# A change to a kernel

A Trainium2 kernel in raw Bass. Each change is traced through the code before it is run; then its result is given, and at the end why.

## The inputs

From the reference program:

~~~python
D_MODEL = 1024
BATCH = 1
SEQ = 256
DEPTH = 2
A_HEADS = 8
A_HEAD_DIM = 64
A_WIDTH = A_HEADS * A_HEAD_DIM
MOBA_BLOCK = 256
MOBA_TOPK = 3
MOBA_Q_CHUNK = 64
REL_BUCKETS = 32
REL_MAX_DIST = 128
S5_WIDTH = D_MODEL - A_WIDTH
S5_GROUP = 16
S5_GROUPS = S5_WIDTH // S5_GROUP
S5_STATE = 64
C_HEADS = 8
C_HEAD_DIM = D_MODEL // C_HEADS
C_WIDTH = C_HEADS * C_HEAD_DIM
C_CONV = 4
C_CHUNK = 64
D_FF = 4 * D_MODEL
N_EVEN = (DEPTH + 1) // 2
N_ODD = DEPTH // 2
DN_ALPHA = (2 * DEPTH) ** 0.25
DN_BETA = (8 * DEPTH) ** -0.25
LN_EPS = 1e-5
RMS_EPS = 1e-6
L2_EPS = 1e-6
NEG_INF = -1e30
kernel_name = 'moba_s5_gated_deltanet_deepnorm_hybrid'
~~~

The reference program's inputs, by name, type and shape:

~~~text
x: float32 [1, 256, 1024]
rel_table: float32 [32, 8]
ev_w_in: float32 [1, 1024, 2048]
ev_w_out: float32 [1, 1024, 1024]
s5_lambda_re: float32 [1, 32, 64]
s5_lambda_im: float32 [1, 32, 64]
s5_b_re: float32 [1, 32, 64, 16]
s5_b_im: float32 [1, 32, 64, 16]
s5_c_re: float32 [1, 32, 16, 64]
s5_c_im: float32 [1, 32, 16, 64]
s5_d: float32 [1, 512]
s5_log_dt: float32 [1, 32]
s5_w_glu: float32 [1, 512, 512]
s5_b_glu: float32 [1, 512]
od_w_in: float32 [1, 1024, 4112]
od_conv_w: float32 [1, 4, 3072]
od_a_log: float32 [1, 8]
od_dt_bias: float32 [1, 8]
od_norm_w: float32 [1, 128]
od_w_out: float32 [1, 1024, 1024]
ln_mix_g: float32 [2, 1024]
ln_mix_b: float32 [2, 1024]
mlp_w1: float32 [2, 1024, 4096]
mlp_w2: float32 [2, 4096, 1024]
ln_ffn_g: float32 [2, 1024]
ln_ffn_b: float32 [2, 1024]
~~~

## The kernel

This version passes the check below. Parts that the changes do not touch are left out, as marked.

~~~python
import math
from contextlib import ExitStack
import concourse.bass as bass
from concourse import mybir
P = 128
SEQ = 256
DM = 1024
TM = SEQ // P
KC = DM // P
NW = 512
AH, AD = 8, 64
AW = AH * AD
SG, SH, SN = 32, 16, 64
SW = SG * SH
NJ = SG // 2
CH, CD, CONV, CK = 8, 128, 4, 64
# ... lines 17 to 19 left out
LN_EPS, RMS_EPS, L2_EPS = 1e-5, 1e-6, 1e-6
# ... lines 21 to 28 left out
RAW, SPL = 8, 4
EV_IN, EV_OUT, GLU = 0, 16, 20
MLP_A = 26
OD_IN = MLP_A + 8 * FB
OD_OUT = OD_IN + 32
# ... lines 34 to 37 left out
LEVELS = 5
HP = P // 2
C_CH = C_LVL + LEVELS * HP
# ... lines 41 to 45 left out
def build(nc, x, rel_table, ev_w_in, ev_w_out, lam_re, lam_im, b_re, b_im, c_re, c_im, s5_d,
# ... lines 47 to 49 left out
    ALU, ACT, AX = mybir.AluOpType, mybir.ActivationFunctionType, mybir.AxisListType
    MUL, ADD, SUB, MAX = ALU.mult, ALU.add, ALU.subtract, ALU.max
    ctx = ExitStack()
    with ctx:
        def sb(name, shape, dt=f32):
            return ctx.enter_context(nc.sbuf_tensor(name, shape, dt))
        def sem(name):
            return ctx.enter_context(nc.semaphore(name))
# ... lines 58 to 71 left out
        arena = sb("arena", [P, 22000])
        ps = ctx.enter_context(nc.psum_tensor("ps", [P, 8, NW], f32))
        ident = cst[:, C_ID:C_ID + P]
        class Carve:
            def __init__(self):
                self.at = 0
            def __call__(self, *shape, rows=P):
                n = int(math.prod(shape))
                v = arena[0:rows, self.at:self.at + n]
# ... lines 81 to 86 left out
        A = Carve()
# ... lines 88 to 90 left out
        tab33 = A(AH, rows=BUCKETS + 1)
# ... lines 92 to 94 left out
        prow = A(P, rows=104)
# ... lines 96 to 100 left out
        ldt = A(2, rows=NJ)
# ... lines 102 to 118 left out
        A = Carve()
        convT = A(24, SEQ)
        kTd, qTd, vTd = convT[:, 0:8, :], convT[:, 8:16, :], convT[:, 16:24, :]
        gate = A(TM, DM)
        dv, kw, kdec = A(TM, CH, CD), A(TM, CH, CD), A(TM, CH, CD)
        NT, intraT = A(TM, CH, P), A(TM, CH, P)
        TT = A(TM, CH, P)
        T = vTd.rearrange("p a (b c) -> p (a b) c", b=2).rearrange("p (m h) c -> p m h c", m=TM)
        XX = lnp[:, 0, :].rearrange("p (a b c) -> p a b c", a=4, b=4)
        dec = A(2, 4, P)
        SM = A(24, TM, CH)
        sm = [SM[:, i] for i in range(24)]
        (BETA, XG, AXX, E1, W1, LW, DD, EQ, GR, EG, NEGEG, EKD, GC, IK, RK, DINV, SSK, SSQ, RQ, BRK2,
         BRK, CC, BB) = range(23)
        ba_b = sm[BB]
# ... lines 134 to 140 stand in the diff
        wba = sb("wba", [P, KC, 16])
        nw = sb("nw", [P, CD])
        wbh = sb("wbh", [P, KC, 16], f32r)
        wbl = sb("wbl", [P, KC, 16], f32r)
        alog = sb("alog", [P, CH])
        dtb = sb("dtb", [P, CH])
        egl = sb("egl", [P, 4, CH])
        scratch = nc.dram_tensor("bias_rows", [AH, GW], f32, kind="Internal").ap()
        loaded = [sem(f"slab_loaded{i}") for i in range(RAW)]
        hi_ready = sem("hi_ready")
        lo_ready = sem("lo_ready")
        slab_used = sem("slab_used")
        s_x = [sem(f"x_loaded{m}") for m in range(TM)]
        acc_ready = sem("acc_ready")
        s_cst, s_small, s_lnp = sem("consts_loaded"), sem("small_loaded"), sem("lnp_loaded")
        s_bias_in, s_bias_out = sem("bias_rows_stored"), sem("bias_loaded")
        s_out = sem("out_stored")
        s_l1 = sem("layer1_small_loaded")
        s_zero, s_c, c_padded, s_ident = sem("pads_cleared"), sem("c_loaded"), sem("c_padded"), sem("ident_loaded")
        dve_ch, act_ch, pool_ch = sem("dve_chain"), sem("act_chain"), sem("pool_chain")
        xt_ps, xt_hi, xt_lo = sem("xt_in_psum"), sem("xt_hi"), sem("xt_lo")
        ln_var, ln_rstd, ln_done = sem("ln_var"), sem("ln_rstd"), sem("ln_done")
        h_row, ht_ps, ht_hi, ht_lo = sem("h_rows"), sem("ht_in_psum"), sem("ht_hi"), sem("ht_lo")
        g_row, t_ps, t_sb = sem("proj_rows"), sem("projT_in_psum"), sem("projT")
        s_tab, s_prow, s_b, s_wba, wb_split = (
            sem("s_tab"), sem("s_prow"), sem("s_b"), sem("s_wba"), sem("wb_split"))
        tab_ready, phases_ready, rot_ready, rot_done, scan_done = (
            sem("tab_ready"), sem("phases_ready"), sem("rot_ready"), sem("rot_done"), sem("scan_done"))
        unrot_sin, unrot_cos, states_ready, h_relu = (
            sem("unrot_sin"), sem("unrot_cos"), sem("states_ready"), sem("h_relu"))
        t_init, tt_ps, tt_sb, t_first, conv_first = (
            sem("tt_init"), sem("tt_ps"), sem("tt_sb"), sem("t_first"), sem("conv_first"))
        gate_w, s5_dt, s5_ang, s5_mag = (
            sem("gate_w"), sem("s5_dt"), sem("s5_ang"), sem("s5_mag"))
        s5_par, par_ps, prow_ps, bias_ps, bias_row_sb = (
            sem("s5_par"), sem("par_ps"), sem("prow_ps"), sem("bias_ps"), sem("bias_row_sb"))
        params_sb, ph_done, b_padded, b_ps, bT_sb = (
            sem("params_sb"), sem("ph_done"), sem("b_padded"), sem("b_ps"), sem("bT_sb"))
        c_ps, cT_sb, x_ps, y_done, y_sum = (
            sem("c_ps"), sem("cT_sb"), sem("x_ps"), sem("y_done"), sem("y_sum"))
        gelu_hi, gelu_lo, z_ps, z_sig, ssm_rows = (
            sem("gelu_hi"), sem("gelu_lo"), sem("z_ps"), sem("z_sig"), sem("ssm_rows"))
        ssm_hi, ssm_lo, att_sc, att_max, att_exp = (
            sem("ssm_hi"), sem("ssm_lo"), sem("att_sc"), sem("att_max"), sem("att_exp"))
        att_pt_ps, att_pt_sb, att_o, att_rows, conv_done = (
            sem("att_pt_ps"), sem("att_pt_sb"), sem("att_o"), sem("att_rows"), sem("conv_done"))
        sq_done, ss_ps, v_silu, t1_ps, g1_row = (
            sem("sq_done"), sem("ss_ps"), sem("v_silu"), sem("t1_ps"), sem("g1_row"))
        ba_ps, ba_sb, gate_exp, cum_ps, cum_exp = (
            sem("ba_ps"), sem("ba_sb"), sem("gate_exp"), sem("cum_ps"), sem("cum_exp"))
        g_ready, dec_in, dec_ready, norm_in, norm_out = (
            sem("g_ready"), sem("dec_in"), sem("dec_ready"), sem("norm_in"), sem("norm_out"))
        kk_ps, nt_ready, rows_ps, rows_sb, nt_ps = (
            sem("kk_ps"), sem("nt_ready"), sem("rows_ps"), sem("rows_sb"), sem("nt_ps"))
        xx_ready, tx_ps, t_done, wt_ps, wt_sb = (
# ... lines 196 to 204 stand in the diff
        def psq(b, n=1):
            return ps[:, b:b + n, :].rearrange("p a b -> p (a b)")
        def in_slab(w, col, k):
            return w[256 * k:256 * k + 256, col:col + NW].rearrange("(a p) n -> p a n", p=P)
        EV_COLS = [3 * AW, 0, AW, 2 * AW]
        OD_COLS = [DM, DM + NW, 0, NW, 2 * DM, 2 * DM + NW, 3 * DM, 3 * DM + NW]
        def hi(act, s, i=0):
# ... lines 212 to 214 left out
            act.activation(whi[:, s % SPL], raw[:, s % RAW], ACT.Copy).then_inc(hi_ready, 1)
        def lo(dve, s, i=0):
            dve.wait_ge(hi_ready, s + 1 + 8 * i)
            dve.tensor_tensor(wlo[:, s % SPL], raw[:, s % RAW], whi[:, s % SPL].bitcast(f32),
                              SUB).then_inc(lo_ready, 1)
        def row_product(pe, s, m, bank, left, k0, first, last):
            lh, ll = left
            q, rows, o = s % SPL, slice(m * P, m * P + P), ps[:, bank, :]
            for kk in range(2):
                a, b = first and kk == 0, last and kk == 1
                pe.matmul(o, lh[:, k0 + kk, rows], whi[:, q, kk, :], start=a, stop=False)
                pe.matmul(o, lh[:, k0 + kk, rows], wlo[:, q, kk, :], start=False, stop=False)
                ins = pe.matmul(o, ll[:, k0 + kk, rows], whi[:, q, kk, :], start=False, stop=b)
# ... lines 228 to 242 left out
        def xt_transposes(pe, m, banks, src):
            for q, bank in enumerate(banks):
                for j in range(4):
                    c = 4 * q + j
                    ins = pe.transpose(ps[:, bank, j * P:j * P + P], src[:, m, c * P:c * P + P], ident)
                ins.then_inc(xt_ps, 1)
        XT_X, XT_ATT, XT_LN0, XT_LN1, XT_GDN, XT_LN2 = 0, 4, 6, 10, 14, 18
        def xt_upper(act, at, m, banks):
            for q, bank in enumerate(banks):
                act.wait_ge(xt_ps, at + q + 1)
                act.activation(xh[:, 4 * q:4 * q + 4, m * P:m * P + P],
                               ps[:, bank, :].rearrange("p (a b) -> p a b", a=4), ACT.Copy).then_inc(xt_hi, 1)
        def xt_lower(dve, at, m, banks):
            for q, bank in enumerate(banks):
                dve.wait_ge(xt_hi, at + q + 1)
                dve.tensor_tensor(xl[:, 4 * q:4 * q + 4, m * P:m * P + P],
                                  ps[:, bank, :].rearrange("p (a b) -> p a b", a=4),
                                  xh[:, 4 * q:4 * q + 4, m * P:m * P + P].bitcast(f32), SUB).then_inc(xt_lo, 1)
        SUM_END = (GLU + 6, MLP_A + 8 * FB, OD_OUT + 8, MLP_B + 8 * FB)
        LAST_HALF = (2, 2, 4, 2)
        def ln_stats(dve, r, m, chain):
            for j in range(2):
# ... lines 265 to 269 left out
                chain(dve.scalar_tensor_tensor(half, half, ALPHA, ps[:, 2 * m + j, :], MUL, ADD))
# ... lines 271 to 273 left out
            chain(dve.tensor_scalar(lnr[:, m:m + 1], lnm[:, m, 1:2], LN_EPS, None, ADD))
            dve.reciprocal(lnr[:, m:m + 1], lnr[:, m:m + 1]).then_inc(ln_var, 1)
        def ln_sqrt(act, r, m):
            act.wait_ge(ln_var, 2 * r + m + 1)
            act.activation(lnr[:, m:m + 1], lnr[:, m:m + 1], ACT.Sqrt).then_inc(ln_rstd, 1)
        def ln_apply(dve, r, m, chain):
# ... lines 280 to 284 left out
            dve.scalar_tensor_tensor(xrow[:, m, :], xrow[:, m, :], lnr[:, m:m + 1], lnp[:, 1, :],
                                     MUL, ADD).then_inc(ln_done, 1)
        def norm_act(act, r, at, s0):
# ... lines 288 to 290 left out
            xt_upper(act, at, 0, (4, 5))
            ln_sqrt(act, r, 1)
            xt_upper(act, at + 2, 1, (6, 7))
        def norm_dve(dve, r, at, chain):
# ... lines 295 to 297 left out
            xt_lower(dve, at, 0, (4, 5))
            ln_apply(dve, r, 1, chain)
            xt_lower(dve, at + 2, 1, (6, 7))
        def norm_pe(pe, r, at, m):
            pe.wait_ge(ln_done, TM * r + m + 1)
            xt_transposes(pe, m, (4 + 2 * m, 5 + 2 * m), xrow)
            pe.wait_ge(xt_lo, at + 2 * m + 2)
        @block.sync
        def _(sp):
# ... lines 307 to 342 left out
            for n in range(2):
                for k in range(4):
                    load(OD_OUT + 4 * n + k, in_slab(od_w_out[0], n * NW, k))
# ... lines 346 to 352 left out
            def chain(ins):
                n[0] += 1
                ins.then_inc(s, 1)
                eng.wait_ge(s, n[0])
# ... lines 357 to 364 left out
        def _(pool):
# ... lines 366 to 369 left out
            pool.sem_inc(s_zero, 1)
# ... lines 371 to 377 left out
            def tables(q):
                j, t = 2 * q, q % 2
                fine = [v[:, j:j + 2, 0:16].unsqueeze(2).to_broadcast([P, 2, 16, 16]) for v in (cost, sint)]
                rough = [v[:, j:j + 2, 16:32].unsqueeze(3).to_broadcast([P, 2, 16, 16]) for v in (cost, sint)]
# ... lines 382 to 392 left out
                pool.tensor_tensor(ts_, ts_, tt, ADD).then_inc(tab_ready, 1)
# ... lines 394 to 409 left out
            for s in range(MLP_A, MLP_A + 4):
                lo(pool, s)
            with pool.Fori(0, FB) as j:
                squares(0, j)
            for s in range(OD_IN, OD_IN + 4):
                lo(pool, s)
            for b in range(4):
                pool.wait_ge(nt_ready, b + 1)
                pair = cst[:, C_PAIR:C_PAIR + P].unsqueeze(1).to_broadcast([P, 4, P])
                chain(pool.tensor_tensor(tile4(TT, b), tile4(NT, b), pair, MUL))
                pool.tensor_tensor(tile4(TT, b), tile4(TT, b), ident.unsqueeze(1).to_broadcast([P, 4, P]),
                                   ADD).then_inc(t_init, 1)
            pool.wait_ge(g1_row, TM * 8)
            for m in range(TM):
# ... lines 424 to 429 stand in the diff
                squares(1, j)
        @block.scalar
        def _(act):
            chain = chained(act, act_ch)
            act.dma_start(ldt, log_dt[0].rearrange("(j g) -> j g", g=2)).then_inc(s_small, 16)
# ... lines 435 to 449 left out
            act.dma_start(alog[:, :], a_log.to_broadcast([P, CH])).then_inc(s_l1, 16)
            act.dma_start(dtb[:, :], dt_bias.to_broadcast([P, CH])).then_inc(s_l1, 16)
            act.dma_start(nw[:, :], norm_w.to_broadcast([P, CD])).then_inc(s_l1, 16)
# ... lines 453 to 459 left out
            for m in range(TM):
                xt_upper(act, XT_X + 2 * m, m, (4 + 2 * m, 5 + 2 * m))
# ... lines 462 to 475 left out
            def rows_out(g, dst):
                for m in range(TM):
                    act.wait_ge(slab_used, EV_IN + 4 * g + 4)
                    act.activation(dst[:, m, :], ps[:, 4 + m, :], ACT.Copy).then_inc(g_row, 1)
            def transposed_out(g, dst, scale):
                act.wait_ge(t_ps, g + 1)
                act.activation(dst.rearrange("p a b -> p (a b)"), psq(2, 2), ACT.Copy,
# ... lines 483 to 491 left out
            act.activation(wbh[:, :, :], wba[:, :, :], ACT.Copy).then_inc(wb_split, 1)
# ... lines 493 to 504 left out
            for h in range(AH):
# ... lines 506 to 517 left out
                act.activation(att_pt, ps[:, 5, 0:GW], ACT.Copy).then_inc(att_pt_sb, 1)
            for m in range(TM):
                xt_upper(act, XT_ATT + m, m, (4 + m,))
            for c in range(4):
                act.wait_ge(y_sum, c + 1)
                chain(act.activation(yT[:, c, :], yT[:, c, :], ACT.Gelu_apprx_tanh))
                act.activation(fh[:, c, :], yT[:, c, :], ACT.Copy).then_inc(gelu_hi, 1)
# ... lines 525 to 530 left out
            for c in range(4):
                act.wait_ge(ssm_rows, c + 1)
                act.activation(xh[:, 4 + c, :], yT[:, c, :], ACT.Copy).then_inc(ssm_hi, 1)
            for s in range(GLU + 4, GLU + 6):
                hi(act, s)
            def lnp_load(g, b):
                for k, w in enumerate((g, b)):
                    act.dma_start(lnp[:, k, :], w.unsqueeze(0).to_broadcast([P, DM])).then_inc(s_lnp, 16)
# ... lines 539 to 547 left out
            def ht_upper(layer, i=0, j0=0):
                for q in range(2):
                    act.wait_ge(ht_ps, 2 * (FB * layer + j0) + q + 1 + 2 * i)
                    act.activation(fh[:, 2 * q:2 * q + 2, :],
                                   ps[:, 6 + q, :].rearrange("p (a b) -> p a b", a=2),
                                   ACT.Copy).then_inc(ht_hi, 1)
# ... lines 554 to 569 left out
            def conv_last_tap(g):
                act.wait_ge(t1_ps, g + 1)
                c0 = OD_COLS[g] // P
                for c in range(4):
                    i = 24 * (CONV - 1) + c0 + c
                    ins = act.activation(convT[:, 4 * g + c, :], ps[:, 2 + c // 2, (c % 2) * SEQ:(c % 2) * SEQ + SEQ],
                                         ACT.Copy, scale=params[:, i:i + 1])
                ins.then_inc(conv_first, 1)
            def conv_silu(g):
# ... lines 579 to 581 left out
                if g < 4:
# ... lines 583 to 585 left out
                    act.activation(sqT, v, ACT.Square).then_inc(sq_done, 1)
                else:
                    ins.then_inc(v_silu, 1)
            def od_rows_out(g):
# ... lines 590 to 592 left out
                for m in range(TM):
                    act.wait_ge(slab_used, OD_IN + 4 * g + 4)
                    if g < 6:
                        act.activation(stage[:, g % 2, m, :], ps[:, b + m, :], ACT.Copy).then_inc(g1_row, 1)
                    else:
                        act.activation(gate[:, m, (g - 6) * NW:(g - 5) * NW], ps[:, b + m, :],
                                       ACT.Silu).then_inc(g1_row, 1)
            for g in range(7):
                hi(act, OD_IN + 4 * (g + 1))
                if g == 1:
                    act.wait_ge(ba_sb, 3)
                    act.activation(sm[LW], sm[W1], ACT.Ln).then_inc(gate_exp, 1)
                hi(act, OD_IN + 4 * (g + 1) + 1)
                if 1 <= g <= 6:
# ... lines 607 to 612 stand in the diff
                    act.activation(sm[BETA], ba_b, ACT.Exp, scale=-1.0).then_inc(gate_exp, 1)
                    act.activation(alog[:, :], alog[:, :], ACT.Exp).then_inc(gate_exp, 1)
                    act.wait_ge(ba_sb, 2)
                    act.activation(sm[E1], sm[AXX], ACT.Exp, scale=-1.0).then_inc(gate_exp, 1)
                if g == 1:
                    act.wait_ge(ba_sb, 4)
                    act.activation(sm[EG], sm[GC], ACT.Exp).then_inc(cum_exp, 1)
                    act.activation(egl[:, :, :].rearrange("p a b -> p (a b)"), ps[:, 1, 64:96],
                                   ACT.Exp).then_inc(cum_exp, 1)
# ... lines 622 to 631 stand in the diff
            od_rows_out(7)
            def out_of_bank(b, dst, s):
                act.activation(tile4(dst, b), ps[:, 4 + b, :].rearrange("p (a b) -> p a b", a=4),
                               ACT.Copy).then_inc(s, 1)
            for b in range(4):
                act.wait_ge(tt_ps, b + 1)
                out_of_bank(b, T, t_first)
            for n in range(4, 4 * LEVELS + 4):
                act.wait_ge(tt_ps, n + 1)
                out_of_bank(n % 4, TT, tt_sb)
            for b in range(4):
                act.wait_ge(wt_ps, b + 1)
                out_of_bank(b, WT, wt_sb)
            for s in range(OD_OUT, OD_OUT + 4):
# ... lines 646 to 660 stand in the diff
            for s in range(OD_OUT + 4, OD_OUT + 8):
                hi(act, s)
            norm_act(act, 2, XT_LN2, MLP_B)
            act.wait_ge(ln_done, TM * 3)
            lnp_load(ln_ffn_g[1], ln_ffn_b[1])
# ... lines 666 to 669 left out
        def _(dve):
            chain = chained(dve, dve_ch)
            dve.wait_ge(s5_dt, 1)
            dtb3 = ldt.unsqueeze(2).to_broadcast([NJ, 2, SN])
# ... lines 674 to 678 left out
            chain(dve.tensor_scalar(nn, th, 1 / TWO_PI, ROUND, MUL, ADD))
            chain(dve.tensor_scalar(nn, nn, ROUND, None, SUB))
            chain(dve.scalar_tensor_tensor(rr, nn, -PI_A, th, MUL, ADD))
            chain(dve.scalar_tensor_tensor(rr, nn, -PI_B, rr, MUL, ADD))
            chain(dve.scalar_tensor_tensor(rr, nn, -PI_C, rr, MUL, ADD))
# ... lines 684 to 687 left out
            chain(dve.tensor_tensor(den, den, th, ADD))
            chain(dve.reciprocal(den, den))
# ... lines 690 to 692 left out
            chain(dve.tensor_scalar(ar1, s2, -2.0, 1.0, MUL, ADD))
# ... lines 694 to 698 left out
            chain(dve.tensor_tensor(th, th, s1, ADD))
# ... lines 700 to 705 left out
            chain(dve.tensor_scalar(par16[:, 3, :], rr, ROUND16, ROUND16, ADD, SUB))
# ... lines 707 to 713 left out
            def perp(k):
                return par[:, k, :].unsqueeze(2).to_broadcast([P, NJ, 32])
            tv = cst[:, C_T:C_T + 32].unsqueeze(1).to_broadcast([P, NJ, 32])
            chain(dve.tensor_tensor(ph, perp(3), tv, MUL))
            for step in range(2):
                chain(dve.tensor_scalar(pr, ph, ROUND, ROUND, ADD, SUB))
                chain(dve.tensor_tensor(ph, ph, pr, SUB))
                if step == 0:
                    chain(dve.tensor_tensor(pr, perp(4), tv, MUL))
                    chain(dve.tensor_tensor(ph, ph, pr, ADD))
            dve.sem_inc(ph_done, 1)
            for m in range(TM):
                xt_lower(dve, XT_X + 2 * m, m, (4 + 2 * m, 5 + 2 * m))
            for s in range(0, 4):
                lo(dve, s)
            dve.wait_ge(s_b, 32)
            dve.wait_ge(s_zero, 1)
            def coef(k):
                return par[:, k, :].unsqueeze(2).to_broadcast([P, NJ, SH])
            for r, (b1, b2, op) in enumerate(((bre, bim, SUB), (bim, bre, ADD))):
                dve.tensor_tensor(btmp, coef(1), b1, MUL)
                chain(dve.tensor_tensor(btm2, coef(2), b2, MUL))
                for g in range(2):
                    rows = slice(SN * g, SN * g + SN)
                    ins = dve.tensor_tensor(bpad[rows, r, :, SH * g:SH * g + SH], btmp[rows], btm2[rows], op)
                chain(ins)
            dve.sem_inc(b_padded, 1)
            for s in range(4, 8):
                lo(dve, s)
            dve.wait_ge(b_ps, 1)
            dve.tensor_copy(bT.rearrange("p a b c -> p (a b c)"), psq(2, 2)).then_inc(bT_sb, 1)
            dve.wait_ge(c_ps, 1)
            dve.tensor_copy(cT[:, 0].rearrange("p b c -> p (b c)"), psq(0))
            dve.tensor_scalar(cT[:, 1].rearrange("p b c -> p (b c)"), psq(1), -1.0, None, MUL).then_inc(cT_sb, 1)
# ... lines 748 to 774 left out
            def unrotate(q):
# ... lines 776 to 778 left out
                dve.tensor_tensor(him, him, sim, ADD).then_inc(states_ready, 1)
            def skip_sum(c):
                dve.wait_ge(y_done, 2 * c + 2)
                dve.scalar_tensor_tensor(yT[:, c, :], uT[:, c, :], params[:, 96 + c:97 + c],
                                         ps[:, 6 + c % 2, 0:SEQ], MUL, ADD).then_inc(y_sum, 1)
# ... lines 784 to 824 left out
            for m in range(TM):
                dve.tensor_tensor(stage[:, 1, m, :].rearrange("p (h d) -> p h d", h=AH),
                                  ps[:, 2 + m, :].rearrange("p (h d) -> p h d", h=AH),
                                  att_rs[:, m, :].unsqueeze(2).to_broadcast([P, AH, AD]),
                                  MUL).then_inc(att_rows, 1)
            for m in range(TM):
                xt_lower(dve, XT_ATT + m, m, (4 + m,))
# ... lines 832 to 834 left out
            for s in range(GLU, GLU + 4):
                lo(dve, s)
# ... lines 837 to 842 left out
            for s in range(GLU + 4, GLU + 6):
                lo(dve, s)
# ... lines 845 to 853 left out
            def mlp(base, layer):
                dve.wait_ge(lo_ready, base + 4)
                for k in range(4, 8):
                    lo(dve, base + k)
                with dve.Fori(0, FB - 1) as j:
                    lo(dve, base + 8, j)
                    lo(dve, base + 9, j)
                    ht_lower(layer, j)
                    lo(dve, base + 10, j)
                    lo(dve, base + 11, j)
                    for k in range(12, 16):
                        lo(dve, base + k, j)
# ... lines 866 to 872 left out
            dve.tensor_copy(ba_b, ba[:, :, 0:CH]).then_inc(ba_sb, 1)
            chain(dve.tensor_tensor(sm[XG], ba[:, :, CH:2 * CH],
                                    dtb[:, :].unsqueeze(1).to_broadcast([P, TM, CH]), ADD))
            chain(dve.tensor_scalar(sm[AXX], sm[XG], -1.0, None, MUL))
            dve.tensor_tensor(sm[AXX], sm[AXX], sm[XG], MAX).then_inc(ba_sb, 1)
            def conv(g):
                dve.wait_ge(conv_first, g + 1)
                c0 = OD_COLS[g] // P
                for tap in range(CONV - 2, -1, -1):
                    d = CONV - 1 - tap
                    for c in range(4):
# ... lines 884 to 886 left out
                        ins = dve.scalar_tensor_tensor(o, src, w, o, MUL, ADD)
# ... lines 888 to 890 left out
            def gates_middle():
                dve.wait_ge(gate_exp, 3)
                chain(dve.tensor_scalar(sm[BETA], sm[BETA], 1.0, None, ADD))
                dve.reciprocal(sm[BETA], sm[BETA])
                dve.tensor_scalar(sm[W1], sm[E1], 1.0, None, ADD).then_inc(ba_sb, 1)
# ... lines 896 to 898 left out
                chain(dve.tensor_tensor(sm[DD], sm[DD], sm[EQ], ADD))
                chain(dve.reciprocal(sm[DD], sm[DD]))
                chain(dve.tensor_tensor(sm[E1], sm[E1], sm[DD], MUL))
            def gates_end():
                dve.wait_ge(gate_exp, 4)
                chain(dve.tensor_tensor(sm[LW], sm[LW], sm[EQ], ADD))
                chain(dve.tensor_tensor(sm[E1], sm[E1], sm[LW], MUL))
                chain(dve.scalar_tensor_tensor(sm[GR], sm[XG], 0.0, sm[E1], MAX, ADD))
                dve.scalar_tensor_tensor(sm[GR], sm[GR], -1.0, alog[:, :].unsqueeze(1).to_broadcast([P, TM, CH]),
# ... lines 908 to 913 left out
            def norms():
                dve.wait_ge(ss_ps, 4)
                ss = ps[:, 0, 0:32].rearrange("p (c m) -> p m c", m=TM)
                dve.tensor_scalar(sm[SSK], ss[:, :, 0:CH], L2_EPS, None, ADD)
                chain(dve.tensor_scalar(sm[SSQ], ss[:, :, CH:2 * CH], L2_EPS, None, ADD))
                dve.reciprocal(sm[SSQ], sm[SSQ])
                chain(dve.reciprocal(sm[IK], sm[SSK]))
                dve.tensor_tensor(sm[BRK2], sm[BETA], sm[IK], MUL).then_inc(norm_in, 1)
            for g in range(7):
# ... lines 923 to 928 stand in the diff
                lo(dve, OD_IN + 4 * (g + 1) + 2)
                if g == 1:
                    sums_out()
# ... lines 932 to 938 stand in the diff
                m, h0, base = b // 2, 4 * (b % 2), 3 * (b % 2)
                dve.wait_ge(kk_ps, b + 1)
                if b >= 2:
                    dve.wait_ge(nt_ready, b - 1)
                for h in range(4):
                    ins = dve.scalar_tensor_tensor(dec[:, b % 2, h, :], ps[:, base, h * P:h * P + P],
                                                   sm[GC][:, m, h0 + h:h0 + h + 1], negm, SUB, ADD)
                ins.then_inc(dec_in, 1)
            def decayed(b):
                m, h0, base = b // 2, 4 * (b % 2), 3 * (b % 2)
                dve.wait_ge(dec_ready, b + 1)
                for h in range(4):
                    dve.scalar_tensor_tensor(intraT[:, m, h0 + h, :], ps[:, base + 2, h * P:h * P + P],
                                             sm[RK][:, m, h0 + h:h0 + h + 1], dec[:, b % 2, h, :], MUL, MUL)
                for h in range(4):
                    ins = dve.scalar_tensor_tensor(NT[:, m, h0 + h, :], ps[:, base + 1, h * P:h * P + P],
                                                   sm[BRK2][:, m, h0 + h:h0 + h + 1], dec[:, b % 2, h, :], MUL, MUL)
                ins.then_inc(nt_ready, 1)
            decay_logs(0)
            dve.wait_ge(cum_exp, 3)
            dve.tensor_tensor(sm[BRK], sm[BETA], sm[RK], MUL)
# ... lines 960 to 969 stand in the diff
                dve.wait_ge(rows_ps, 2 * m + 1)
                dve.tensor_tensor(dv[:, m], psq(0, 2).rearrange("p (a b) -> p a b", a=CH),
                                  rowb(sm[DINV], m), MUL).then_inc(rows_sb, 1)
                dve.wait_ge(rows_ps, 2 * m + 2)
                kr = psq(2 + 2 * m, 2).rearrange("p (a b) -> p a b", a=CH)
                dve.tensor_tensor(kw[:, m], kr, rowb(sm[NEGEG], m), MUL)
                dve.tensor_tensor(kdec[:, m], kr, rowb(sm[EKD], m), MUL).then_inc(rows_sb, 1)
            def mask_level(lev):
                c = C_LVL + (lev - 1) * HP
                mask = cst[:, c:c + HP].unsqueeze(1).to_broadcast([P, 4, HP])
                for b in range(4):
                    dve.wait_ge(nt_ps, 4 * lev + b - 3)
                    dve.tensor_tensor(XX[:, b], ps[:, b, 0:SEQ].rearrange("p (a b) -> p a b", a=4), mask,
                                      MUL).then_inc(xx_ready, 1)
            mask_level(1)
            for lev in range(1, LEVELS + 1):
                for b in range(4):
                    dve.wait_ge(tx_ps, 4 * lev + b - 3)
                    t = left(tile4(T, b), lev)
# ... lines 989 to 1036 stand in the diff
            norm_dve(dve, 2, XT_LN2, chain)
            mlp(MLP_B, 1)
            for m in range(TM):
                ln_stats(dve, 3, m, chain)
                ln_apply(dve, 3, m, chain)
        @block.tensor
        def _(pe):
# ... lines 1044 to 1059 left out
            for m in range(TM):
                pe.wait_ge(s_x[m], 16)
                xt_transposes(pe, m, (4 + 2 * m, 5 + 2 * m), xrow)
# ... lines 1063 to 1071 left out
            pe.wait_ge(xt_lo, 4)
# ... lines 1073 to 1090 left out
            def inputs(q):
# ... lines 1092 to 1097 left out
                for jj in range(2):
                    i = 2 * (q % 2) + jj
                    rows = slice(32 * i, 32 * i + 32)
                    for r in range(2):
                        ins = pe.matmul(ps[:, jj, r * SEQ:r * SEQ + SEQ], bT[rows, r, c, :], uT[rows, c, :],
# ... lines 1103 to 1165 left out
            pe.wait_ge(xt_lo, XT_LN0)
# ... lines 1167 to 1230 left out
            for m in range(TM):
                rows = slice(m * P, m * P + P)
                for k in range(KC):
                    o = ps[:, 1, 16 * m:16 * m + 16]
                    pe.matmul(o, xh[:, k, rows], wbh[:, k, :], start=k == 0, stop=False)
                    pe.matmul(o, xh[:, k, rows], wbl[:, k, :], start=False, stop=False)
                    ins = pe.matmul(o, xl[:, k, rows], wbh[:, k, :], start=False, stop=k == KC - 1)
            ins.then_inc(ba_ps, 1)
            def od_project(g, ks):
                b = 4 + 2 * (g % 2)
                if g >= 2 and ks[0] == 0:
                    pe.wait_ge(g1_row, TM * (g - 1))
                for k in ks if g else ():
                    slab_product(pe, OD_IN + 4 * g + k, (b, b + 1), left_x, 2 * k, k == 0, k == 3)
# ... lines 1245 to 1274 left out
            for g in range(7):
                od_project(g, (0, 1))
# ... lines 1277 to 1280 left out
                od_project(g, (2, 3))
                if 2 <= g <= 5:
                    lengths(g - 2)
            def kk_products(b):
                m, h0, base = b // 2, 4 * (b % 2), 3 * (b % 2)
                rows = slice(m * P, m * P + P)
                if b == 0:
                    pe.wait_ge(conv_done, 6)
                    pe.wait_ge(norm_in, 1)
# ... lines 1290 to 1294 left out
                for h in range(4):
                    c = slice(h * P, h * P + P)
                    pe.matmul(ps[:, base, c], sm[GR][:, m, h0 + h:h0 + h + 1].to_broadcast([P, P]), up,
                              start=True, stop=True)
                    pe.matmul(ps[:, base + 1, c], kTd[:, h0 + h, rows], kTd[:, h0 + h, rows], start=True, stop=True)
                    ins = pe.matmul(ps[:, base + 2, c], kTd[:, h0 + h, rows], qTd[:, h0 + h, rows],
                                    start=True, stop=True)
                ins.then_inc(kk_ps, 1)
            def rows_of(src, m, bank):
                for h in range(CH):
# ... lines 1305 to 1312 stand in the diff
            kk_products(3)
            od_project(7, (2,))
            pe.wait_ge(nt_ready, 4)
            pe.wait_ge(v_silu, 2)
            rows_of(vTd, 0, 0)
            rows_of(kTd, 0, 2)
            od_project(7, (3,))
            pe.wait_ge(rows_sb, 1)
            rows_of(vTd, 1, 0)
            rows_of(kTd, 1, 4)
# ... lines 1323 to 1334 left out
            def level_second(lev, b):
                pe.wait_ge(xx_ready, 4 * lev + b - 3)
                if lev > 1:
                    pe.wait_ge(tt_sb, 4 * lev + b - 7)
                for h in range(4):
                    ins = pe.matmul(ps[:, b, SEQ + h * HP:SEQ + h * HP + HP], tile4(TT, b)[:, h, :], XX[:, b, h, :],
                                    start=True, stop=True)
                ins.then_inc(tx_ps, 1)
            for b in range(4):
# ... lines 1344 to 1348 left out
                transposed(TT, b)
            for b in range(4):
                level_first(1, b)
            for lev in range(1, LEVELS + 1):
                for b in range(4):
                    level_second(lev, b)
                for b in range(4):
                    pe.wait_ge(t_done, 4 * lev + b - 3)
                    if lev > 1:
                        pe.wait_ge(tt_sb, 4 * lev + b - 7)
# ... lines 1359 to 1405 stand in the diff
            out_slabs(0, 0)
            pe.wait_ge(o_rows, TM)
            xt_transposes(pe, 1, (4, 5), gate)
            pe.wait_ge(xt_lo, XT_GDN + 4)
            out_slabs(0, 1)
# ... lines 1411 to 1413 left out
def constant_tile():
# ... lines 1415 to 1417 left out
    same = i // CK == j // CK
# ... lines 1419 to 1423 left out
    for lev in range(1, LEVELS + 1):
# ... lines 1425 to 1427 left out
    for n in range(2):
        c[:, C_CH + n * P:C_CH + n * P + P] = i // CK == n
# ... lines 1430 to 1470 left out
~~~

## The check

Each version is built for the chip and then run in the instruction-level simulator with its race detector on. The run must end, and the outputs must be finite and agree with the reference within bounds. A version can fail by a data race, a semaphore race, a deadlock, NaN or inf, wrong values, a read of memory that it has not written, or a refusal by the build. The simulator fills memory that was never written with NaN and refuses most reads of bytes that still belong to an earlier tile. The race detector takes semaphore waits and drains, with what follows from them, as order. Queue order serves between TensorE's matmuls and transposes, except in the row-tile case below; on another engine it does not order a compute instruction's write after an earlier compute instruction's read, whatever the distance. It also counts as data races, when nothing orders them, two engines on one PSUM bank and 32-partition quadrant, reads included; two matmuls from different row tiles of one tiling mode into one bank and quadrant; and two Pool instructions in which different Q7 cores both read or both write the same 16 partitions, the cores being counted from each operand's start partition. A wait on an engine's compute instruction covers its earlier compute instructions. Most reads of SBUF or PSUM bytes last written under another tensor's name are refused, padding included.

## Change 1, to the kernel above

~~~diff
--- before.py
+++ after.py
@@ -134,7 +134,7 @@
         WT = T
         vnew = kw
         S = [None, NT[:, 0], NT[:, 1], lnp[:, 1, :].rearrange("p (a b) -> p a b", a=CH)]
-        obuf = XX.rearrange("p a b c -> p (a b c)")
+        obuf = [XX.rearrange("p a b c -> p (a b c)"), kdec[:, 0].rearrange("p a b -> p (a b)")]
         sqT = kdec[:, 0].rearrange("p a b -> p (a b)").rearrange("p (a b) -> p a b", a=4)
         def osq(m):
             return intraT[:, m].rearrange("p a b -> p (a b)")
@@ -196,9 +196,9 @@
             sem("xx_ready"), sem("tx_ps"), sem("t_done"), sem("wt_ps"), sem("wt_sb"))
         v_ps, vnew_done, kv_ps, s_ready, o2_ps = (
             sem("v_ps"), sem("vnew_done"), sem("kv_ps"), sem("s_ready"), sem("o2_ps"))
-        o2_sb, o_sum, o_sq, rms_in, rms_out = (
-            sem("o2_sb"), sem("o_sum"), sem("o_sq"), sem("rms_in"), sem("rms_out"))
-        o_rows = sem("o_rows")
+        o2_sb, o_state, o_sum, o_sq, rms_in, rms_out = (
+            sem("o2_sb"), sem("o_state"), sem("o_sum"), sem("o_sq"), sem("rms_in"), sem("rms_out"))
+        o_rows, s_scaled = sem("o_rows"), sem("states_scaled")
         block = ctx.enter_context(nc.Block())
         def bc(ap, shape):
             return ap.to_broadcast(shape)
@@ -424,6 +424,13 @@
                 g3 = gate[:, m, :].rearrange("p (h d) -> p h d", h=CH)
                 ins = pool.tensor_tensor(g3, g3, nw[:, :].unsqueeze(1).to_broadcast([P, CH, CD]), MUL)
             ins.then_inc(gate_w, 1)
+            for n in (1, 2):
+                for hh in range(2):
+                    heads = slice(4 * hh, 4 * hh + 4)
+                    pool.wait_ge(s_ready, 2 * n + hh - 1)
+                    pool.tensor_tensor(S[n + 1][:, heads, :], S[n][:, heads, :],
+                                       egl[:, n, heads].unsqueeze(2).to_broadcast([P, 4, CD]),
+                                       MUL).then_inc(s_scaled, 1)
             for s in range(MLP_B, MLP_B + 4):
                 lo(pool, s)
             with pool.Fori(0, FB) as j:
@@ -607,6 +614,11 @@
                     conv_last_tap(g - 1)
                 for k in (2, 3):
                     hi(act, OD_IN + 4 * (g + 1) + k)
+                if g == 6:
+                    act.wait_ge(norm_in, 1)
+                    act.activation(sm[RK], sm[IK], ACT.Sqrt).then_inc(norm_out, 1)
+                    act.activation(sm[DINV], sm[SSK], ACT.Sqrt).then_inc(norm_out, 1)
+                    act.activation(sm[RQ], sm[SSQ], ACT.Sqrt).then_inc(norm_out, 1)
                 od_rows_out(g)
                 if g == 0:
                     act.wait_ge(ba_sb, 1)
@@ -622,10 +634,6 @@
                     act.activation(sm[EKD], sm[EKD], ACT.Exp).then_inc(cum_exp, 1)
                 if g >= 1:
                     conv_silu(g - 1)
-            act.wait_ge(norm_in, 1)
-            act.activation(sm[RK], sm[IK], ACT.Sqrt).then_inc(norm_out, 1)
-            act.activation(sm[DINV], sm[SSK], ACT.Sqrt).then_inc(norm_out, 1)
-            act.activation(sm[RQ], sm[SSQ], ACT.Sqrt).then_inc(norm_out, 1)
             for b in range(4):
                 act.wait_ge(dec_in, b + 1)
                 act.activation(dec[:, b % 2], dec[:, b % 2], ACT.Exp).then_inc(dec_ready, 1)
@@ -646,15 +654,12 @@
                 hi(act, s)
             for m in range(TM):
                 act.wait_ge(o2_ps, m + 1)
-                if m:
-                    act.wait_ge(o_rows, m)
-                act.activation(obuf, psq(6, 2), ACT.Copy).then_inc(o2_sb, 1)
+                act.activation(obuf[m], psq(6, 2), ACT.Copy).then_inc(o2_sb, 1)
                 act.wait_ge(o_sum, m + 1)
-                act.activation(osq(m), obuf, ACT.Square).then_inc(o_sq, 1)
+                act.activation(osq(m), obuf[m], ACT.Square).then_inc(o_sq, 1)
                 act.wait_ge(rms_in, m + 1)
                 act.activation(sm[CC][:, m, :], sm[CC][:, m, :], ACT.Sqrt).then_inc(rms_out, 1)
-                if m == 0:
-                    xt_upper(act, XT_GDN, 0, (6, 7))
+            xt_upper(act, XT_GDN, 0, (2, 3))
             act.wait_ge(o_rows, TM)
             lnp_load(ln_mix_g[1], ln_mix_b[1])
             xt_upper(act, XT_GDN + 2, 1, (4, 5))
@@ -923,6 +928,8 @@
                 lo(dve, OD_IN + 4 * (g + 1))
                 if g == 1:
                     gates_end()
+                if g == 6:
+                    norms()
                 lo(dve, OD_IN + 4 * (g + 1) + 1)
                 if g >= 1:
                     conv(g - 1)
@@ -932,7 +939,6 @@
                 lo(dve, OD_IN + 4 * (g + 1) + 3)
                 if g == 0:
                     gates_middle()
-            norms()
             negm = cst[:, C_NEG:C_NEG + P]
             dve.wait_ge(norm_out, 3)
             def decay_logs(b):
@@ -960,10 +966,13 @@
             dve.tensor_tensor(sm[EKD], sm[EKD], sm[RK], MUL)
             dve.tensor_scalar(sm[NEGEG], sm[EG], -1.0, None, MUL)
             chain(dve.tensor_scalar(sm[RQ], sm[RQ], CD ** -0.5, None, MUL))
-            for b in range(4):
-                if b < 3:
-                    decay_logs(b + 1)
-                decayed(b)
+            decay_logs(1)
+            decayed(0)
+            decayed(1)
+            decay_logs(2)
+            decay_logs(3)
+            decayed(2)
+            decayed(3)
             def rowb(v, m):
                 return v[:, m, :].unsqueeze(2).to_broadcast([P, CH, CD])
             for m in range(TM):
@@ -989,48 +998,72 @@
                     dve.tensor_tensor(t, t, half_bank(b, 1, lev), SUB).then_inc(t_done, 1)
                 if lev < LEVELS:
                     mask_level(lev + 1)
-            for s in range(OD_OUT, OD_OUT + 4):
-                lo(dve, s)
-            for n in range(4):
+            def new_values(n):
                 m, rows = n // 2, slice(CK * (n % 2), CK * (n % 2) + CK)
-                if n == 3:
-                    xt_lower(dve, XT_GDN, 0, (6, 7))
-                dve.wait_ge(v_ps, n + 1)
-                dve.tensor_tensor(vnew[rows, m], psq(0, 2)[rows].rearrange("p (a b) -> p a b", a=CH),
-                                  sm[BRK][rows, m, :].unsqueeze(2).to_broadcast([CK, CH, CD]),
-                                  MUL).then_inc(vnew_done, 1)
-                if n < 3:
-                    s4 = S[n + 1]
+                for hh in range(2):
+                    heads = slice(4 * hh, 4 * hh + 4)
+                    dve.wait_ge(v_ps, 2 * n + hh + 1)
+                    dve.tensor_tensor(vnew[rows, m, heads], ps[rows, hh, :].rearrange("p (a b) -> p a b", a=4),
+                                      sm[BRK][rows, m, heads].unsqueeze(2).to_broadcast([CK, 4, CD]),
+                                      MUL).then_inc(vnew_done, 1)
+            def next_state(n):
+                for hh in range(2):
+                    s4 = S[n + 1][:, 4 * hh:4 * hh + 4, :]
+                    kv = ps[:, 2 + hh, :].rearrange("p (a b) -> p a b", a=4)
+                    dve.wait_ge(kv_ps, 2 * n + hh + 1)
                     if n:
-                        chain(dve.tensor_tensor(s4, S[n], egl[:, n, :].unsqueeze(2).to_broadcast([P, CH, CD]), MUL))
-                    dve.wait_ge(kv_ps, n + 1)
-                    kv = psq(2, 2).rearrange("p (a b) -> p a b", a=CH)
-                    if n:
+                        dve.wait_ge(s_scaled, 2 * n + hh - 1)
                         dve.tensor_tensor(s4, s4, kv, ADD).then_inc(s_ready, 1)
                     else:
                         dve.tensor_copy(s4, kv).then_inc(s_ready, 1)
-                if n % 2:
-                    rr_ = slice(0, P) if m else slice(CK, P)
-                    nr = P if m else CK
-                    dve.wait_ge(o2_sb, m + 1)
-                    chain(dve.tensor_tensor(osq(m)[rr_].rearrange("p (a b) -> p a b", a=CH),
-                                            psq(4, 2)[rr_].rearrange("p (a b) -> p a b", a=CH),
-                                            sm[EG][rr_, m, :].unsqueeze(2).to_broadcast([nr, CH, CD]), MUL))
-                    chain(dve.tensor_tensor(obuf[rr_], obuf[rr_], osq(m)[rr_], ADD))
-                    dve.sem_inc(o_sum, 1)
-                    dve.wait_ge(o_sq, m + 1)
-                    cc, rq = sm[CC][:, m, :], sm[RQ][:, m, :]
-                    chain(dve.reduce_sum(cc, osq(m).rearrange("p (a b) -> p a b", a=CH), AX.X))
-                    chain(dve.tensor_tensor(cc, cc, rq, MUL))
-                    chain(dve.tensor_tensor(cc, cc, rq, MUL))
-                    chain(dve.tensor_scalar(cc, cc, 1.0 / CD, RMS_EPS, MUL, ADD))
-                    dve.reciprocal(cc, cc).then_inc(rms_in, 1)
-                    dve.wait_ge(rms_out, m + 1)
-                    chain(dve.tensor_tensor(cc, cc, rq, MUL))
-                    ob3 = obuf.rearrange("p (a b) -> p a b", a=CH)
-                    chain(dve.tensor_tensor(ob3, ob3, cc.unsqueeze(2).to_broadcast([P, CH, CD]), MUL))
-                    dve.wait_ge(gate_w, 1)
-                    dve.tensor_tensor(gate[:, m, :], gate[:, m, :], obuf, MUL).then_inc(o_rows, 1)
+            def out_state_part(m):
+                rr_, nr = (slice(0, P), P) if m else (slice(CK, P), CK)
+                dve.wait_ge(o2_ps, m + 1)
+                dve.tensor_tensor(osq(m)[rr_].rearrange("p (a b) -> p a b", a=CH),
+                                  psq(4, 2)[rr_].rearrange("p (a b) -> p a b", a=CH),
+                                  sm[EG][rr_, m, :].unsqueeze(2).to_broadcast([nr, CH, CD]), MUL).then_inc(o_state, 1)
+            def out_sum(m):
+                rr_ = slice(0, P) if m else slice(CK, P)
+                dve.wait_ge(o_state, m + 1)
+                dve.wait_ge(o2_sb, m + 1)
+                dve.tensor_tensor(obuf[m][rr_], obuf[m][rr_], osq(m)[rr_], ADD).then_inc(o_sum, 1)
+            def out_norm(m):
+                dve.wait_ge(o_sq, m + 1)
+                cc, rq = sm[CC][:, m, :], sm[RQ][:, m, :]
+                chain(dve.reduce_sum(cc, osq(m).rearrange("p (a b) -> p a b", a=CH), AX.X))
+                chain(dve.tensor_tensor(cc, cc, rq, MUL))
+                chain(dve.tensor_tensor(cc, cc, rq, MUL))
+                chain(dve.tensor_scalar(cc, cc, 1.0 / CD, RMS_EPS, MUL, ADD))
+                dve.reciprocal(cc, cc).then_inc(rms_in, 1)
+            def out_gate(m):
+                cc, rq = sm[CC][:, m, :], sm[RQ][:, m, :]
+                ob3 = obuf[m].rearrange("p (a b) -> p a b", a=CH)
+                dve.wait_ge(gate_w, 1)
+                chain(dve.tensor_tensor(gate[:, m, :], gate[:, m, :], obuf[m], MUL))
+                dve.wait_ge(rms_out, m + 1)
+                chain(dve.tensor_tensor(cc, cc, rq, MUL))
+                g3 = gate[:, m, :].rearrange("p (a b) -> p a b", a=CH)
+                dve.tensor_tensor(g3, g3, cc.unsqueeze(2).to_broadcast([P, CH, CD]), MUL).then_inc(o_rows, 1)
+            new_values(0)
+            for s in range(OD_OUT, OD_OUT + 2):
+                lo(dve, s)
+            next_state(0)
+            new_values(1)
+            lo(dve, OD_OUT + 2)
+            next_state(1)
+            out_state_part(0)
+            new_values(2)
+            lo(dve, OD_OUT + 3)
+            next_state(2)
+            out_sum(0)
+            new_values(3)
+            out_norm(0)
+            out_state_part(1)
+            out_sum(1)
+            out_gate(0)
+            out_norm(1)
+            out_gate(1)
+            xt_lower(dve, XT_GDN, 0, (2, 3))
             xt_lower(dve, XT_GDN + 2, 1, (4, 5))
             for s in range(OD_OUT + 4, OD_OUT + 8):
                 lo(dve, s)
@@ -1305,8 +1338,8 @@
                     ins = pe.transpose(ps[:, bank + h // 4, (h % 4) * P:(h % 4) * P + P],
                                        src[:, h, m * P:m * P + P], ident)
                 ins.then_inc(rows_ps, 1)
+            od_project(7, (0,))
             kk_products(0)
-            od_project(7, (0,))
             kk_products(1)
             od_project(7, (1,))
             kk_products(2)
@@ -1359,47 +1392,73 @@
                     transposed(T, b)
                     if lev < LEVELS:
                         level_first(lev + 1, b)
+            def values_inside(n, hh):
+                m, rows = n // 2, slice(CK * (n % 2), CK * (n % 2) + CK)
+                if n:
+                    pe.wait_ge(vnew_done, 2 * n + hh - 1)
+                for k in range(4):
+                    h = 4 * hh + k
+                    ins = pe.matmul(ps[rows, hh, k * P:k * P + P], TT[:, m, h, rows], dv[:, m, h, :],
+                                    start=k == 0 or n == 0, stop=n == 0)
+                if n == 0:
+                    ins.then_inc(v_ps, 1)
+            def values_state(n, hh):
+                m, rows = n // 2, slice(CK * (n % 2), CK * (n % 2) + CK)
+                pe.wait_ge(s_ready, 2 * n + hh - 1)
+                for k in range(4):
+                    h = 4 * hh + k
+                    ins = pe.matmul(ps[rows, hh, k * P:k * P + P], WT[:, m, h, rows], S[n][:, h, :],
+                                    start=False, stop=k == 3)
+                ins.then_inc(v_ps, 1)
+            def query_state(n, hh):
+                rows = slice(CK * (n % 2), CK * (n % 2) + CK)
+                for h in range(4 * hh, 4 * hh + 4):
+                    pe.matmul(ps[rows, 4 + hh, (h % 4) * P:(h % 4) * P + P],
+                              qTd[:, h, CK * n:CK * n + CK], S[n][:, h, :], start=True, stop=True)
+            def key_values(n, hh):
+                m, rows = n // 2, slice(CK * (n % 2), CK * (n % 2) + CK)
+                pe.wait_ge(vnew_done, 2 * n + hh + 1)
+                for h in range(4 * hh, 4 * hh + 4):
+                    ins = pe.matmul(ps[:, 2 + hh, (h % 4) * P:(h % 4) * P + P], kdec[rows, m, h, :],
+                                    vnew[rows, m, h, :], start=True, stop=True)
+                ins.then_inc(kv_ps, 1)
+            def intra_values(m):
+                if m:
+                    pe.wait_ge(o2_sb, m)
+                for h in range(CH):
+                    ins = pe.matmul(ps[:, 6 + h // 4, (h % 4) * P:(h % 4) * P + P], intraT[:, m, h, :],
+                                    vnew[:, m, h, :], start=True, stop=True)
+                ins.then_inc(o2_ps, 1)
+            pe.wait_ge(tt_sb, 4 * LEVELS)
+            for hh in range(2):
+                values_inside(0, hh)
             for b in range(4):
-                pe.wait_ge(tt_sb, 4 * LEVELS - 3 + b)
                 for h in range(4):
                     ins = pe.matmul(ps[:, 4 + b, h * P:h * P + P], tile4(kw, b)[:, h, :], tile4(TT, b)[:, h, :],
                                     start=True, stop=True)
                 ins.then_inc(wt_ps, 1)
             pe.wait_ge(wt_sb, 4)
-            for n in range(4):
-                m, par_ = n // 2, n % 2
-                rows = slice(CK * par_, CK * par_ + CK)
-                for h in range(CH):
-                    o = ps[rows, h // 4, (h % 4) * P:(h % 4) * P + P]
-                    if n and h == 0:
-                        pe.wait_ge(s_ready, n)
-                        pe.wait_ge(vnew_done, n)
-                    ins = pe.matmul(o, TT[:, m, h, rows], dv[:, m, h, :], start=True, stop=n == 0)
-                    if n:
-                        ins = pe.matmul(o, WT[:, m, h, rows], S[n][:, h, :], start=False, stop=True)
-                ins.then_inc(v_ps, 1)
-                if n:
-                    if n == 2:
-                        pe.wait_ge(o_sum, 1)
-                    for h in range(CH):
-                        ins = pe.matmul(ps[rows, 4 + h // 4, (h % 4) * P:(h % 4) * P + P],
-                                        qTd[:, h, CK * n:CK * n + CK], S[n][:, h, :], start=True, stop=True)
-                pe.wait_ge(vnew_done, n + 1)
+            for hh in range(2):
+                key_values(0, hh)
+            for n in range(1, 4):
+                for hh in range(2):
+                    values_inside(n, hh)
+                for hh in range(2):
+                    values_state(n, hh)
+                if n == 2:
+                    pe.wait_ge(o_state, 1)
+                for hh in range(2):
+                    query_state(n, hh)
+                if n < 3:
+                    for hh in range(2):
+                        key_values(n, hh)
                 if n == 3:
-                    pe.wait_ge(xt_lo, XT_GDN + 2)
-                if n < 3:
-                    for h in range(CH):
-                        ins = pe.matmul(ps[:, 2 + h // 4, (h % 4) * P:(h % 4) * P + P], kdec[rows, m, h, :],
-                                        vnew[rows, m, h, :], start=True, stop=True)
-                    ins.then_inc(kv_ps, 1)
-                if n == 2:
-                    pe.wait_ge(o_rows, 1)
-                    xt_transposes(pe, 0, (6, 7), gate)
-                if par_:
-                    for h in range(CH):
-                        ins = pe.matmul(ps[:, 6 + h // 4, (h % 4) * P:(h % 4) * P + P], intraT[:, m, h, :],
-                                        vnew[:, m, h, :], start=True, stop=True)
-                    ins.then_inc(o2_ps, 1)
+                    pe.wait_ge(vnew_done, 8)
+                if n % 2:
+                    intra_values(n // 2)
+            pe.wait_ge(o_rows, 1)
+            xt_transposes(pe, 0, (2, 3), gate)
+            pe.wait_ge(xt_lo, XT_GDN + 2)
             def out_slabs(n, m):
                 four_slabs(pe, OD_OUT + 4 * n, m, [(2 * m + n, 2 * k, k == 0, k == 3) for k in range(4)],
                            left_x, acc_ready)
~~~

### Trace

1. Hunks in order.
- `obuf` becomes a pair: XX and `kdec[:, 0]`.
- Semaphores `o_state` and `s_scaled` are new.
- Pool gains state scaling for n = 1, 2: it writes `S[2]`, `S[3]`, reads `S[n]` and `egl`.
- ACT moves the three norm Sqrts into g == 6, drops the o_rows wait inside the output loop, and evacuates the first transposes from banks 2, 3.
- DVE moves `norms()` to g == 6 and reorders `decay_logs`/`decayed`.
- The DVE recurrence is split into functions: `new_values` and `next_state`, by half heads, and `out_*`.
- PE swaps `od_project(7,(0,))` and `kk_products(0)`.
- The PE recurrence is rewritten. `values_inside(0, hh)` now stands before the kw·TT products, banks 0, 1; keys in 2, 3; query in 4, 5; intra in 6, 7.

2. Moved norms: can they hang? `norms()` waits `ss_ps` 4. PE runs `lengths(g - 2)` for g = 2..5, so the fourth is issued in its g = 5 trip. The squares for conv group 3 come from ACT `conv_silu(3)`, in ACT trip g = 4. Nothing there needs the g = 6 trip of DVE. ACT's `wait_ge(norm_in, 1)` follows its hi calls for slabs 28 to 31 of OD_IN, so DVE's lo calls around `norms()` are fed. It closes. `norms()` reads bank 0, and `kk_products(0)` still waits `norm_in`.

3. PE swap: `od_project(7,(0,))` writes banks 6, 7 (b = 4 + 2·1) after `g1_row` TM·6 = 12; `kk_products(0)` uses banks 0..2 after `conv_done` 6. No shared bank, no circular need.

4. Decay order. `decay_logs(2)` writes `dec[:, 0]`, last read by `decayed(0)`, and waits `nt_ready` 1; `decay_logs(3)` writes `dec[:, 1]` and waits 2, given by `decayed(1)`. Both producers precede on DVE. kk_ps 3 and 4 must come from PE with nt_ready 1 and 2 at most by bank parity; the guarding lines 1290-1294 are left out, but `decayed(0)` and `decayed(1)` are done before these waits. No cycle in the printed lines.

5. Bits in banks 0, 1. For n = 1, hh = 0, `values_inside` has start only at k = 0 on rows 64..127. The Trainium skill's PSUM page says that flag clears the whole bank on the written quadrants, so k = 1..3 find clear bits and overwrite, then `values_state` with start=False adds. For n = 2, rows 0..63 are quadrants 0, 1, likewise. Values hold.

6. Bank turnover. `values_inside(n, hh)` waits `vnew_done` 2n+hh-1: n=1 gives 1, 2; n=3 gives 5, 6. `new_values(n-1)` half hh raises it to exactly that. `values_state` waits `s_ready` 2n+hh-1, matching `next_state(n-1)`. `key_values(1, 0)` waits `vnew_done` 3, issued on DVE after both reads of `next_state(0)`, so banks 2, 3 are free. `query_state(2)` waits `o_state` 1, after the read of banks 4, 5. All close.

7. Who else touches the buffer that the first `new_values` writes? The diff context keeps `vnew = kw`. `new_values(0)` with hh = 0 does `wait_ge(v_ps, 1)`, then writes `vnew[0:64, 0, 0:4]`, which is `kw[0:64, 0, 0:4]`. In the new PE stream `v_ps` becomes 1 at the last matmul of `values_inside(0, 0)`, and only afterwards comes

`pe.matmul(ps[:, 4 + b, ...], tile4(kw, b)[:, h, :], tile4(TT, b)[:, h, :], ...)`

for b = 0..3. With b = 0 this reads kw of m = 0, heads 0..3, on all partitions (the b to m, h0 mapping is the one `decay_logs` prints), and b = 1 reads heads 4..7.

8. Does another wait hold DVE back? The instructions between DVE's last `t_done` and `new_values(0)` are none: the old lo calls on OD_OUT now follow it. Level 5's `tx_ps` waits cover only earlier PE work. `new_values(0)` carries no wait on `wt_ps` or `wt_sb`. In the old stream `v_ps` was raised after `pe.wait_ge(wt_sb, 4)`, which sat after all sixteen kw products; that ordering has gone. `pe.wait_ge(wt_sb, 4)` now orders only `key_values` and later work. PE waits `vnew_done` only in `key_values(0, 0)`, again after the kw reads, so it gives no order from those reads to the DVE write. PE and DVE are separate queues, ordered only through semaphores per the Trainium skill's overview. The DVE write and PE reads of kw in m = 0 are unordered: a write after read race, for both halves.

9. Remaining places. `obuf[1]` is `kdec[:, 0]`; its last PE readers are `key_values(1, hh)`, before `o2_ps` reaches 2, which ACT awaits. `osq(m)` is written by DVE after `o2_ps` m+1, so intraT's reads are done. Pool's `S[2] = NT[:, 1]` waits `s_ready` 1, far past NT's readers; the DVE add waits `s_scaled` 2n+hh-1, which is 1, 2 for n = 1 and 3, 4 for n = 2. `xt_transposes` into 2, 3 waits `o_rows` 1, after `next_state(2)` on DVE.

10. Deadlock in the recurrence? PE issues values_inside(0), kw products, waits wt_sb (ACT, independent of DVE), then key_values(0) waits `vnew_done` 1 from DVE, which needs only `v_ps`. `next_state(1)` needs Pool, which waits `s_ready` 1, 2 after `gate_w`. The chain moves forward, so the run would end.

11. Forecast: the kw/vnew overlap exists on every schedule, since no semaphore path joins the kw products to `new_values(0)`. The detector should report it at the first DVE write of vnew. Wrong numbers might also follow if the write lands before the PE read, but the race is met first.

Verdict before the run: it fails with a data race (chance of passing: 3 in 100).

### Result

The version failed with a data race.

~~~text
RaceCondition: Single-core race (core 0)
WRITE(arena) without proper synchronization with prior op READ(arena) which is PE instruction #2280, but this WRITE is only synchronized with PE instructions through #2275.
Prior Instruction I-4655 :  PE Matmult out=[dt.float32@ps_set+2048:[[4096, 128], [1, 128]]] in=[dt.float32@arena_set+18432:[[22000, 128], [1, 128]], dt.float32@arena_set+10240:[[22000, 128], [1, 128]]] start_tensor_calc=True stop_tensor_calc=True tile_size=(128, 128) tile_position=(0, 0) 
Current Instruction I-2318 : DVE TensorTensor wait:S[v_ps]>=1 out=[dt.float32@arena_set+10240:[[22000, 64], [1, 512]]] in=[dt.float32@ps_set:[[4096, 64], [1, 512]], dt.float32@arena_set+21824:[[22000, 64], [1, 4], [0, 128]]] op=AluOpType.mult  update:S[vnew_done]++1
~~~

## Trying a fix

Steps 7 and 8 found this. DVE I-2318, released by `v_ps` 1, writes `vnew`, that is `kw`, at arena 10240, while PE #2280 reads it for bank 4; #2275 ends `values_inside(0, 0)`. Each half of `new_values(0)` has to await its own `wt_ps` count.

~~~diff
--- before.py
+++ after.py
@@ -1004,4 +1004,6 @@
                     heads = slice(4 * hh, 4 * hh + 4)
                     dve.wait_ge(v_ps, 2 * n + hh + 1)
+                    if n == 0:
+                        dve.wait_ge(wt_ps, hh + 1)
                     dve.tensor_tensor(vnew[rows, m, heads], ps[rows, hh, :].rearrange("p (a b) -> p a b", a=4),
                                       sm[BRK][rows, m, heads].unsqueeze(2).to_broadcast([CK, 4, CD]),
~~~

Product b = 0 reads heads 0 to 3 of `kw` for m = 0 and b = 1 reads heads 4 to 7, so counts 1 and 2 of `wt_ps` cover the two writes. The products await only `tt_sb`, so no cycle arises, and the m = 1 writes already follow `wt_sb` through `v_ps`. The remaining risk is a fault hidden behind this one in the left-out lines or the accumulation flags; it looks small. Chance of passing: 86 in 100.

The patched version passed the check.

The pass confirms that counts 1 and 2 of `wt_ps` close the race for both halves, and that the rest of the change holds beside them; the patched version was not run on a chip. This cures the fault with no more order than each half needs. Each half of `new_values(0)` gives up its overlap with the product group that reads its heads, while the first half may still overlap group b = 1. Issuing `values_inside(0, hh)` after those two groups would be another place to mend.

## Why change 1 failed

The deciding rule, that PE and DVE are ordered only by semaphores, is in the Trainium skill's overview. Before the change `v_ps` was first raised after `pe.wait_ge(wt_sb, 4)`, behind all sixteen kw products, and that order protected the alias. With that order gone, a chip could feed overwritten rows of `kw` to the matmul; not run.

The trace in hindsight. The forecast was right, and steps 7 and 8 decided it.

Step 8 is false in "PE waits `vnew_done` only in `key_values(0, 0)`": every `key_values` call waits on it, `values_inside` does for n of 1 to 3, and n == 3 adds a wait for 8. All stand after the kw products, so the conclusion holds.

Step 4 rests partly on the left-out guards of `kk_products`. The patched version settles for the checker the doubts about the norms, bank turnover, `obuf[1]`, `s_scaled` and deadlock, since it differs only in the two waits before the first `vnew` writes.

To carry over. When a matmul group that raises a semaphore is hoisted above other matmuls, list what the waiting engine reads and writes next and resolve its aliases. Then check whether the bypassed matmuls still write what it reads, or still read or write what it writes, with no other wait in between.
